# Two conditioned mixer layers with a dense and a routed feed-forward

A Trainium2 kernel in Tile, and a series of changes to it. Each change is traced through the code, then its result is given.

The kernel runs two mixer layers on 256 tokens, the first followed by a dense feed-forward and the second by eight routed experts. Each weight tile that `Parts` handles is loaded by `nc.sync` into one of six `wraw` buffers and split into a high and a low float32r part, so that `mm3` gets a precise product from three matmuls. In the expert loop `seq` pairs two experts per chunk; `Slots(e, 0)` serves an expert's first 128 tokens and `Slots(e, 1)` those beyond 128, inside `tc.If(n > 128)` blocks. A step copies the sums with `gu_out`, transposes them with `turn`, applies `gate` and `parts`, then issues `up` for the next step and `down` for this one. PSUM gives this loop banks `g0` and `g1`, two `tr` banks and the output banks; `tc.manual_schedule` keeps PE, Activation and DVE in the order of the code, and tracked tile dependencies supply the waits.

## The inputs

The reference program's inputs, by name, type and shape:

~~~text
x: float32 [1, 256, 1024]
c: float32 [1, 1024]
ada_w: float32 [2, 1024, 6144]
ada_b: float32 [2, 6144]
norm_mix_g: float32 [2, 1024]
norm_ffn_g: float32 [2, 1024]
w_in: float32 [2, 1024, 3360]
b_in: float32 [2, 3360]
cmp_pe: float32 [2, 2, 32, 64]
cmp_w1: float32 [2, 2, 2048, 128]
cmp_w2: float32 [2, 2, 128, 64]
conv_w: float32 [2, 4, 1024]
conv_b: float32 [2, 1024]
mlstm_norm_g: float32 [2, 512]
w_out: float32 [2, 1024, 1024]
ffn_w_gate: float32 [1, 1024, 2816]
ffn_w_up: float32 [1, 1024, 2816]
ffn_w_down: float32 [1, 2816, 1024]
router_w: float32 [1, 1024, 8]
moe_w_gate: float32 [1, 8, 1024, 3584]
moe_w_up: float32 [1, 8, 1024, 3584]
moe_w_down: float32 [1, 8, 3584, 1024]
final_norm_g: float32 [1024]
~~~

## The kernel

This version passes the check below. Parts that the changes do not touch are left out, as marked.

~~~python
from contextlib import ExitStack
import numpy as np
import concourse.bass as bass
import concourse.tile as tile
from concourse import mybir
from concourse._compat import with_exitstack
FT = mybir.dt.float32
FR = mybir.dt.float32r
I32 = mybir.dt.int32
U32 = mybir.dt.uint32
AF = mybir.ActivationFunctionType
OP = mybir.AluOpType
AX = mybir.AxisListType
EN = mybir.EngineType
PSUM = bass.MemoryType.PSUM
D = 1024
S = 256
KC = 8
NEG = -1e30
EPS = 1e-6
NH = 8
FF0 = 2816
FFE = 3584
NE = 8
C_GM, C_GF, C_ADA, C_BT, C_CW, C_CB, C_NG, C_PE = 0, 8, 16, 64, 80, 112, 120, 124
C_PER = 156
C_C = 2 * C_PER
C_FIN = C_C + 8
N_COLS = C_FIN + 8
SH1, SC1, G1, SH2, SC2, G2 = range(6)
@with_exitstack
def block_kernel(ctx, tc, x, cols, rows, ada_w, w_in, cmp_w1, cmp_w2, w_out,
# ... lines 33 to 35 left out
    con = ctx.enter_context(tc.tile_pool(name="con", bufs=1))
    wp = ctx.enter_context(tc.tile_pool(name="wp", bufs=1))
    sm = ctx.enter_context(tc.tile_pool(name="sm", bufs=2))
    pp = ctx.enter_context(tc.tile_pool(name="pp", bufs=1, space=PSUM))
    def bank(tag, bufs):
        return pp.tile([128, 512], FT, name=tag, tag=tag, bufs=bufs)
    turn_of = [0]
    def ring():
        turn_of[0] ^= 1
        return bank(f"g{turn_of[0]}", 1)
    def tbank():
        return bank("tr", 2)
    def sbank():
        return bank("sc", 2)
    def ybank(i):
        return bank(f"y{i}", 1)
    ct = con.tile([128, N_COLS], FT, name="ct")
    nc.sync.dma_start(ct, cols)
    xt = con.tile([128, 2, D], FT, name="xt")
    ident = con.tile([128, 128], FT, name="ident")
    ones = con.tile([128, 128], FT, name="ones")
# ... lines 57 to 59 left out
    upper = con.tile([128, 128], FT, name="upper")
# ... lines 61 to 63 left out
    mcp = mcs.enter_context(tc.tile_pool(name="mcp", bufs=1))
    sp = mcs.enter_context(tc.tile_pool(name="st", bufs=2))
    rsel = mcp.tile([64, 10], FR, name="rsel")
    rhl = mcp.tile([64, 512], FR, name="rhl")
    iota_f = con.tile([128, 128], FT, name="iota_f")
    nb = mcp.tile([128, NH, 256], FT, name="nb")
    mb = mcp.tile([128, 256], FT, name="mb")
    bc = mcp.tile([128, 2, NH, 16], FT, name="bc")
    anyc = con.tile([128, 2], FT, name="anyc")
    vmask = con.tile([128, 2, 4], FT, name="vmask")
    up64 = con.tile([128, 128], FT, name="up64")
    prow = con.tile([128, 2], FT, name="prow")
    rw = con.tile([128, KC, NE], FT, name="rw")
    rt = sp.tile([64, 512], FT, name="rt", tag="tmp")
# ... lines 78 to 80 left out
    def bias_rows():
        with tc.tile_pool(name="ini0", bufs=1) as ini:
            o6 = ini.tile([64, 10], FT, name="o6")
            o7 = ini.tile([64, 10], FT, name="o7")
# ... lines 85 to 90 left out
            rhi = ini.tile([64, 512], FR, name="rhi")
# ... lines 92 to 94 left out
    def constants():
        gp.iota(iota_f, pattern=[[1, 128]], base=1, channel_multiplier=0,
                allow_small_or_imprecise_dtypes=True)
        with tc.tile_pool(name="ini", bufs=1) as ini:
            dist = ini.tile([128, 256], FT, name="dist")
# ... lines 100 to 108 left out
            dc = ini.tile([128, 2, 16], FT, name="dc")
# ... lines 110 to 129 left out
    mhalf = con.tile([128, 8], FT, name="mhalf")
    dve.memset(mhalf, -0.5)
    csil = con.tile([128, KC], FT, name="csil")
# ... lines 133 to 135 left out
    def raw_tile(a, n):
        w = wp.tile([128, 2048], FT, name="wraw", tag="wraw", bufs=6)
        return w[:, :a * n].rearrange("p (a n) -> p a n", a=a)
    def load(src, a, n):
        v = raw_tile(a, n)
        nc.sync.dma_start(v, src)
        return v
    class Parts:
        def __init__(self, v, a, n, where=None):
            self.v, self.a, self.n = v, a, n
            self.pool, self.tag, self.bufs = where or (wp, "w", 3)
        def new(self, name):
            w = self.pool.tile([128, 2048], FR, name=name, tag=name + self.tag, bufs=self.bufs)
            return w[:, :self.a * self.n].rearrange("p (a n) -> p a n", a=self.a)
        def hi(self):
            self.wh = self.new("whi")
            act.copy(self.wh, self.v)
            return self
        def lo(self):
            self.wl = self.new("wlo")
            dve.tensor_tensor(self.wl, self.v, self.wh.bitcast(FT), op=OP.subtract)
            return self
        def both(self):
            return self.hi().lo()
    def rows_of(w, r0, a, c0, n):
        return w[r0:r0 + 128 * a, c0:c0 + n].rearrange("(a p) n -> p a n", p=128)
    def col(l, which, n=8):
        c0 = l * C_PER + which
        return ct[:, c0:c0 + n]
    adc = con.tile([128, 2, 6, KC], FT, name="adc")
    def ada(l, i, row=None, tag="acc", on_pe=None):
        box = {}
        def tile_step(k2):
            if k2 == 0:
                box["acc"] = con.tile([128, D], FT, name="acc", tag=tag, bufs=1)
# ... lines 171 to 197 left out
        def end():
# ... lines 199 to 201 left out
            g[l, i] = con.tile([128, D], FT, name="grow", tag="grow", bufs=1)
# ... lines 203 to 216 left out
    def row_of(dst, cols_, whole=None):
        box = []
        def lay():
            if whole:
                t = con.tile([128, 8, 128], FT, name="dg", tag=whole)
                box.extend([t[:, 0:4], t[:, 4:8]])
            for n in range(2):
                if not whole:
                    box.append(sp.tile([128, 4, 128], FT, name="dg", tag="tmp"))
                dve.tensor_tensor(box[n], ident[:, None, :].to_broadcast([128, 4, 128]),
                                  cols_[:, 4 * n:4 * n + 4, None].to_broadcast([128, 4, 128]), op=OP.mult)
        def total():
            for n in range(2):
                ps = tbank()
                pe.matmul(ps, ones, box[n].rearrange("p a b -> p (a b)"), start=True, stop=True)
                act.copy(dst[:, n * 512:(n + 1) * 512], ps)
        return [lay, total]
    def rms(rst, src, width):
        dve.tensor_scalar(rst, src, 1.0 / width, EPS, op0=OP.mult, op1=OP.add)
        gp.tensor_tensor(rst, rst, mhalf[:, 0:rst.shape[-1]], op=OP.pow)
    class Join:
        def __init__(self, xn, sink=None, add=None, gate=None):
            self.xn, self.sink, self.add, self.gate, self.pool = xn, sink, add, gate, None
            self.ss = sm.tile([128, 2, 2], FT, name="ss")
            self.rs = sm.tile([128, 2], FT, name="rs")
        def norm(self, t):
            self.total(t)
            self.scale(t)
        def total(self, t):
            for n in range(2):
                self.add_part(t, n)
            self.squares(t)
        def add_part(self, t, n):
            if self.add:
                sl = slice(n * 512, (n + 1) * 512)
                tmp = self.pool.tile([128, 512], FT, name=f"sg{n}") if self.pool else \
                    sp.tile([128, 512], FT, name="tmp")
                dve.tensor_tensor(tmp, self.add[t][n], self.gate[:, sl], op=OP.mult)
                dve.tensor_tensor(xt[:, t, sl], xt[:, t, sl], tmp, op=OP.add)
        def squares(self, t):
            for n in range(2):
                sl = slice(n * 512, (n + 1) * 512)
                act.activation(self.xn[t][:, sl], xt[:, t, sl], AF.Square, accum_out=self.ss[:, t, n:n + 1])
        def scale(self, t):
# ... lines 261 to 264 left out
            dve.tensor_scalar(self.xn[t], xt[:, t], r, None, op0=OP.mult)
        def turn(self, t, banks=None):
            self.pt = []
            for c4 in range(2):
                pt = banks[c4]() if banks else tbank()
                for c in range(4):
                    k = 4 * c4 + c
                    pe.transpose(pt[:, c * 128:(c + 1) * 128], self.xn[t][:, k * 128:(k + 1) * 128], ident)
                self.pt.append(pt)
            return self.pt
        def hand(self, t, pts=None, alone=False):
            rest = [self.sink(t, c4, (pts or self.pt)[c4], alone) for c4 in range(2)]
            for f in rest:
                if f:
                    f()
    def h_tiles():
        hh = con.tile([128, KC, S], FR, name="hh", tag="hh")
        hl = con.tile([128, KC, S], FR, name="hl", tag="hl")
        return hh, hl
# ... lines 284 to 292 left out
    def to_h(l, sh, sc, hh, hl):
        def sink(t, c4, pt, alone):
            h32 = sp.tile([128, 512], FT, name="h32", tag="tmp")
# ... lines 296 to 298 left out
            def split():
                (dve.tensor_copy if alone or not c4 else act.copy)(hh[:, ks, tt], hv)
                dve.tensor_tensor(hl[:, ks, tt], hv, hh[:, ks, tt].bitcast(FT), op=OP.subtract)
            return split
        return sink
    def mm3(ps, ah, al, bh, bl, start, stop):
        pe.matmul(ps, ah, bh, start=start, stop=False)
        pe.matmul(ps, al, bh, start=False, stop=False)
        pe.matmul(ps, ah, bl, start=False, stop=stop)
    GROUPS = [(2048, 288, "tok"), (0, 512, "t"), (1024, 512, "t"), (512, 512, "t"), (1536, 512, "t"),
              (2336, 512, "tok"), (2848, 512, "tok")]
    NU = 2 * len(GROUPS)
    def mixer_parts(l):
        mk = [lambda c0=c0, n=n, kq=kq: Parts(load(rows_of(w_in[l], kq * 512, 4, c0, n), 4, n), 4, n)
              for c0, n, _ in GROUPS for kq in range(2)]
        return mk + [lambda k2=k2: Parts(load(rows_of(w_out[l], k2 * 256, 2, 0, D), 2, D), 2, D)
                     for k2 in range(4)]
    def mixer(l, hh, hl, mx, first, follow, side, between, after, early_turn):
# ... lines 317 to 319 left out
        tok = mx.tile([128, 2, 288], FT, name="tok")
        gt = mx.tile([128, 2, 24], FT, name="gt")
        gtv = gt.rearrange("p t (h b) -> p t h b", b=3)
        ga = mx.tile([128, 2, 4], FT, name="ga")
        gb = mx.tile([128, 2, 4], FT, name="gb")
        qT = mx.tile([128, 4, S], FT, name="qT", tag="qT")
        kT = mx.tile([128, 2, S], FT, name="kT")
        x2 = [mx.tile([128, 3, 128], FT, name=f"x2{i}") for i in range(2)]
        w2 = mx.tile([128, 2, 64], FT, name="w2")
        kc_ = mx.tile([128, 2, 16], FT, name="kc_")
        vbd = mx.tile([128, 4, 2, 64], FT, name="vbd")
        pc = mx.tile([128, 2, NH, 16], FT, name="pc")
        pcT = mx.tile([128, S], FT, name="pcT")
        qk = mx.tile([128, 8, S], FT, name="qk", tag="qk")
        vm = mx.tile([128, 2, 512], FT, name="vm", tag="vm")
        om = mx.tile([128, 2, 512], FT, name="om", tag="om")
        mt = mx.tile([128, 2, 4], FT, name="mt")
        rs = mx.tile([128, 2, 4], FT, name="rs")
        nmt = mx.tile([128, 2, 4], FT, name="nmt")
        en = mx.tile([128, 2, 4], FT, name="en")
        ms = mx.tile([128, 2, 4], FT, name="ms")
        dm = [mx.tile([128, 384], FT, name=f"dm{h}") for h in range(4)]
# ... lines 342 to 347 left out
        def unit(p, half, ts=(0, 1)):
            g, kq = p // 2, p % 2
            c0, n, kind = GROUPS[g]
            w = ws[p]
            if kq == 0 and half != 1 and ts[0] == 0:
                st["acc"] = [ring(), ring()]
            pss = st["acc"]
            oo = range(4) if half is None else range(2 * half, 2 * half + 2)
            if kind == "t":
                for b in range(4):
                    bs = slice(b * 128, (b + 1) * 128)
                    pv = pss[b // 2][:, (b % 2) * S:(b % 2 + 1) * S]
                    for o in oo:
                        kc = 4 * kq + o
                        mm3(pv, w.wh[:, o, bs], w.wl[:, o, bs], hh[:, kc], hl[:, kc],
                            kc == 0 and b % 2 == 0, kc == KC - 1 and b % 2 == 1)
                return
            for t in ts:
                tt = slice(t * 128, (t + 1) * 128)
                for o in oo:
                    kc = 4 * kq + o
                    mm3(pss[t][:, :n], hh[:, kc, tt], hl[:, kc, tt], w.wh[:, o], w.wl[:, o], kc == 0, False)
                if kq == 1 and half != 0:
                    r = 3 * l + (c0 - 1824) // 512
                    pe.matmul(pss[t][:, :n], rsel[:, r:r + 1].to_broadcast([64, 128]), rhl[:, :n],
                              start=False, stop=True)
        def blocks():
            return [st["acc"][b // 2][:, (b % 2) * S:(b % 2 + 1) * S] for b in range(4)]
        def gates_a():
# ... lines 377 to 382 left out
            fa = sp.tile([128, 2, 4], FT, name="fa")
# ... lines 384 to 387 left out
            lf = sp.tile([128, 2, 4], FT, name="lf")
            dve.scalar_tensor_tensor(lf, fpre, 0.0, fa, op0=OP.min, op1=OP.subtract)
            st["lf"] = lf
        def gates_b():
            lf = st["lf"]
            ps = tbank()
            pe.matmul(ps[:, 0:4], upper, lf[:, 0], start=True, stop=True)
            pe.matmul(ps[:, 4:8], ones, lf[:, 0], start=True, stop=False)
# ... lines 396 to 398 left out
        def decays(h2):
            ps = tbank()
            bv = ps.rearrange("p (h s) -> p h s", h=2)
            for h in range(2):
# ... lines 403 to 407 left out
            for h in range(2):
                hd = 2 * h2 + h
                for t in range(2):
                    K = 128 * (t + 1)
# ... lines 412 to 435 left out
        def evac_conv():
            st["xq"] = []
            for b, ps in enumerate(blocks()):
                xq = mx.tile([128, S + 3], FT, name="xq", bufs=4)
# ... lines 440 to 453 left out
        def tanhs(b2):
            for i in range(2):
                th = om[:, i, :S]
                act.activation(th, qk[:, 2 * b2 + i], AF.Tanh, scale=0.5)
                st["th", i] = th
        def silus(b2):
            for i in range(2):
                blk = 2 * b2 + i
                dve.scalar_tensor_tensor(qk[:, blk], st["th", i], 1.0, qk[:, blk], op0=OP.add, op1=OP.mult)
        st["conv"] = 0
        def squeeze(i):
            ps = tbank()
            xv = x2[i].rearrange("p g n -> p (g n)")
            for m in range(16):
# ... lines 468 to 471 left out
        def squeezed():
            ps = tbank()
            pv = ps[:, 0:96].rearrange("p (i g n) -> p i g n", i=2, g=3)
            for i in range(2):
                pe.transpose(ps[:, 48 * i:48 * i + 47], st["sq", i], ident[0:47, 0:47])
            for i in range(2):
                hb = sp.tile([128, 1], FT, name="hb")
                dve.tensor_copy(hb, pv[:, i, 2, 0:1])
                hx = sp.tile([128, 2, 15], FT, name="hx")
                he = sp.tile([128, 2, 15], FT, name="he")
                dve.tensor_scalar(hx, pv[:, i, 0:2, 0:15], hb, None, op0=OP.add)
                act.activation(he, hx, AF.Tanh, scale=0.5)
                hs = sp.tile([128, 2, 16], FT, name="hs")
                gp.memset(hs, 0.0)
                st["hid", i] = hx, he, hs
        def spread_a(i):
            hx, he, hs = st["hid", i]
            dve.scalar_tensor_tensor(hs[:, :, 0:15], he, 1.0, hx, op0=OP.add, op1=OP.mult)
            if i:
                st["rep"] = sp.tile([128, 2, 4, 16], FT, name="rep", bufs=1)
                dve.tensor_copy(st["rep"], hs[:, :, None, :].to_broadcast([128, 2, 4, 16]))
        def spread_b(i):
            hx, he, hs = st["hid", i]
            ps2 = tbank()
            if i == 0:
                for g_ in range(2):
# ... lines 498 to 503 left out
            vr = sp.tile([128, 64], FT, name="vr", bufs=1)
# ... lines 505 to 508 left out
        def pooled_a():
            ps = tbank()
            pv = ps[:, :256].rearrange("p (t h n) -> p t h n", t=2, h=NH)
            for t in range(2):
                for j in range(4):
                    pe.matmul(pv[:, t, j:j + 5:4], qT[:, j, t * 128:(t + 1) * 128], kc_, start=True, stop=True)
            mc = sp.tile([128, 2, NH], FT, name="mc")
# ... lines 516 to 520 left out
        def pooled_b():
            mc = sp.tile([128, 2, NH], FT, name="mc")
# ... lines 523 to 527 left out
        def pooled_c():
            ps = tbank()
            for t in range(2):
                pe.transpose(ps[:, t * 128:(t + 1) * 128], pc[:, t].rearrange("p h n -> p (h n)"), ident)
            act.copy(pcT, ps[:, :S])
        def pooled_d():
            for j in range(4):
                pe.matmul(st["yT"][j], vbd[:, j].rearrange("p s d -> p (s d)"), pcT, start=False, stop=j % 2 == 1)
        def scores(i):
# ... lines 537 to 541 left out
            for s in range(2):
                r = slice(64 * s, 64 * s + 64)
                for t in range(2):
                    K = 128 * (t + 1)
# ... lines 546 to 548 left out
        def peaks(i):
            j = i // 2
            mxv = sp.tile([128, 2, 2], FT, name="mxv")
            sbs = [mx.tile([128, 384], FT, name="sb", bufs=4) for s in range(2)]
            for s in range(2):
                for t in range(2):
                    sl = slice(128 * t, 256 * t + 128)
                    K = 128 * (t + 1)
# ... lines 557 to 560 left out
        def exps(i):
            sbs, mxv = st["sb", i]
            den = sp.tile([128, 2, 2], FT, name="den")
# ... lines 564 to 569 left out
        def weigh(i):
# ... lines 571 to 575 left out
            for s in range(2):
                for t in range(2):
                    sl = slice(128 * t, 256 * t + 128)
                    act.activation(sbs[s][:, sl], sbs[s][:, sl], AF.Copy, scale=den[:, t, s:s + 1])
        def turn(i):
            sbs, _ = st["sb", i]
            pa, pb = tbank(), tbank()
            for t in range(2):
                for s in range(2):
                    pe.transpose(pa[:, s * 256 + t * 128:s * 256 + (t + 1) * 128],
                                 sbs[s][:, 128 * t:128 * t + 128], ident)
            for s in range(2):
                pe.transpose(pb[:, s * 128:(s + 1) * 128], sbs[s][:, 256:384], ident)
            st["pt", i] = pa, pb
        def turned(i):
            pa, pb = st["pt", i]
            pt = mx.tile([128, 768], FT, name="pt", tag="pt")
            act.copy(pt[:, 0:512], pa)
            act.copy(pt[:, 512:768], pb[:, 0:256])
            st["at", i] = pt
        def mix(i):
            j, br = i // 2, i % 2
            pt = st["at", i]
            yT = st["yT"]
            first_ = br == 0 and j % 2 == 0
            for s in range(2):
                r = slice(64 * s, 64 * s + 64)
# ... lines 603 to 609 left out
        def keep():
            yh = mx.tile([128, 4, S], FR, name="yh", tag="qT")
            yl = mx.tile([128, 4, S], FR, name="yl", tag="pt")
# ... lines 613 to 617 left out
        def link(hd):
            ps = sbank()
            for t in range(2):
                K = 128 * (t + 1)
# ... lines 622 to 624 left out
        def damp(hd):
            for t in range(2):
                sl = slice(128 * t, 256 * t + 128)
                dve.scalar_tensor_tensor(dm[hd][:, sl], st["ln", hd][:, sl], 0.25 * 128.0 ** -0.5, dm[hd][:, sl],
                                         op0=OP.mult, op1=OP.mult, accum_out=rs[:, t, hd:hd + 1])
        def flip(hd):
            ps = tbank()
            for o in range(3):
                pe.transpose(ps[:, o * 128:(o + 1) * 128], dm[hd][:, o * 128:(o + 1) * 128], ident)
            stt = mx.tile([128, 384], FT, name="sb", bufs=4)
# ... lines 635 to 645 left out
        def denom():
            dve.tensor_tensor(en, ga, mt, op=OP.add)
            act.activation(en, en, AF.Exp, scale=-1.0)
            dve.scalar_tensor_tensor(rs, rs, -1.0, rs, op0=OP.mult, op1=OP.max)
            dve.tensor_tensor(rs, rs, en, op=OP.max)
            dve.tensor_scalar(rs, rs, 2.0, None, op0=OP.mult)
            dve.reciprocal(rs, rs)
# ... lines 653 to 660 left out
        def heads_norm(t):
            hv = st["hm"][:, t].rearrange("p (h e) -> p h e", h=4)
            rms(ms[:, t], ms[:, t], 128)
            dve.tensor_tensor(hv, hv, ms[:, t, :, None].to_broadcast([128, 4, 128]), op=OP.mult)
        def heads_turn():
            st["y"].append([mx.tile([128, 4, S], FR, name="ym", tag=tag) for tag in ("vm", "om")])
            st["hp"] = []
            for h2 in range(2):
                pv = tbank().rearrange("p (h s) -> p h s", h=2)
                for h in range(2):
                    for t in range(2):
# ... lines 672 to 694 left out
        def carry2(h):
            def f():
                for hd in h:
                    carry(hd)
            return f
        def two(f, a, b):
            return lambda: (f(a), f(b))
# ... lines 702 to 709 left out
        st["bq"] = sp.tile([128, 2], FT, name="bq")
        dve.tensor_scalar(st["bq"], col(l, C_BT + 4, 2), 0.125, None, op0=OP.mult)
        for p in range(NU):
# ... lines 713 to 725 left out
            if 0 <= im < 8:
                turn(im)
            if 0 <= i < 8:
                scores(i)
# ... lines 730 to 779 left out
        hm = mx.tile([128, 2, 512], FT, name="hm", tag="qk")
# ... lines 781 to 784 left out
        def piece(p):
            ws.append(make.pop(0)())
            for f in side.get((p, "mid"), []):
                f()
# ... lines 789 to 800 left out
        if early_turn:
# ... lines 802 to 814 left out
            ws[p + 4].lo()
            join.turn(0)
            ws[p + 5].hi()
            out_unit(3, (1,))
# ... lines 819 to 836 left out
    def load_gu(wg, wu, c, kq):
        v = raw_tile(4, 512)
        nc.sync.dma_start(v[:, :, 0:256], rows_of(wg, kq * 512, 4, c * 256, 256))
        nc.sync.dma_start(v[:, :, 256:512], rows_of(wu, kq * 512, 4, c * 256, 256))
        return v
    def ffn_parts(c, kq):
        return Parts(load_gu(ffn_g[0], ffn_u[0], c, kq), 4, 512)
    def dense_ffn(hh, hl, pool, first, follow, side, between, after):
        nch = FF0 // 256
        ys = [[ybank(0), ybank(1)], [sbank(), sbank()]]
        sg, us, ds = [None] * 2, {}, {}
        st = {"g": list(first)}
        tail = []
# ... lines 850 to 856 left out
        def gu_out(t, ps):
            sg[t] = pool.tile([128, 256], FT, name="sg", bufs=4)
            act.activation(sg[t], ps[:, 0:256], AF.Silu)
            dve.tensor_tensor(sg[t], sg[t], ps[:, 256:512], op=OP.mult)
        def next_part(c, kq):
            if c < nch:
# ... lines 863 to 866 left out
        def ahead(c):
            if c == 0:
                p0 = gu_mm(0)
                between()
                gu_out(0, p0)
                a0 = next_part(1, 0).both()
            else:
                a0 = next_part(c + 1, 0).both()
                p0 = gu_mm(0)
                gu_out(0, p0)
            for f in side.get((c, "sum"), []):
                f()
            p1 = gu_mm(1)
            gu_out(1, p1)
            for f in side.get((c, "end"), []):
                f()
            if c == nch - 1:
                down_part(c)
            st["g"] = [a0, next_part(c + 1, 1).both()]
        def turn(c):
            for t in range(2):
                ps = tbank()
                for b in range(2):
                    pe.transpose(ps[:, b * 128:(b + 1) * 128], sg[t][:, b * 128:(b + 1) * 128], ident)
                us[c, t] = pool.tile([128, 2, 256], FR, name="us", bufs=4)
                act.copy(us[c, t][:, 0], ps[:, 0:256])
                dve.tensor_tensor(us[c, t][:, 1], ps[:, 0:256], us[c, t][:, 0].bitcast(FT), op=OP.subtract)
        def down_part(c):
            ds[c] = Parts(load(rows_of(ffn_d[0], c * 256, 2, 0, D), 2, D), 2, D, (pool, "d", 2)).both()
        def down(c, t):
            d, u = ds[c], us[c, t]
            for b in range(2):
                bs = slice(b * 128, (b + 1) * 128)
                for i in range(2):
                    nn = slice(i * 512, (i + 1) * 512)
                    mm3(ys[t][i], u[:, 0, bs], u[:, 1, bs], d.wh[:, b, nn], d.wl[:, b, nn],
                        c == 0 and b == 0, c == nch - 1 and b == 1)
        ahead(0)
        for c in range(nch):
            turn(c)
            if c < nch - 1:
                down_part(c)
# ... lines 909 to 922 left out
    class Final:
        def __init__(self, t, fg, xn):
            self.t, self.fg, self.xn = t, fg, xn
            self.ss = sm.tile([128, 2], FT, name="sf")
        def total(self, n):
            nn = slice(n * 512, (n + 1) * 512)
            act.activation(self.xn[:, self.t, nn], xt[:, self.t, nn], AF.Square, accum_out=self.ss[:, n:n + 1])
        def scale(self):
            self.r = r = sm.tile([128, 1], FT, name="rf")
            dve.tensor_scalar(r, self.ss[:, 0:1], 1.0 / D, EPS, op0=OP.mult, op1=OP.add)
            dve.scalar_tensor_tensor(r, self.ss[:, 1:2], 1.0 / D, r, op0=OP.mult, op1=OP.add)
            gp.tensor_tensor(r, r, mhalf[:, 0:1], op=OP.pow)
# ... lines 935 to 940 left out
    def route(mp, join, hT, pre):
        h2 = con.tile([128, 2, D], FT, name="h2", tag="hh")
        lgp = ring()
        def logits(t):
            for kc in range(KC):
                pe.matmul(lgp[:, t * 8:t * 8 + 8], hT[:, kc, t * 128:(t + 1) * 128], rw[:, kc],
                          start=kc == 0, stop=kc == KC - 1)
        def back(t):
            for n in range(2):
# ... lines 950 to 953 left out
                act.copy(h2[:, t, nn], ps)
        join.turn(0)
        join.total(1)
        join.hand(0)
# ... lines 958 to 960 left out
        back(0)
        join.turn(1)
        join.hand(1)
        logits(1)
        pre[2].hi()
        v8 = mp.tile([128, 2, 8], FT, name="v8")
        i8 = mp.tile([128, 2, 8], U32, name="i8")
# ... lines 968 to 971 left out
        idf = mp.tile([128, 2, 8], FT, name="idf")
        dve.tensor_scalar(idf, i8, 1.0, None, op0=OP.add)
        four = [128, 2, 2, NE]
        oh = mp.tile(four, FT, name="oh")
        dve.tensor_tensor(oh, iota_f[:, None, None, 0:8].to_broadcast(four),
                          idf[:, :, 0:2, None].to_broadcast(four), op=OP.is_equal)
        routed = mp.tile([128, 2, NE], FT, name="routed")
# ... lines 979 to 985 left out
        ew = mp.tile([128, 2, 2], FT, name="ew")
        sw = mp.tile([128, 2], FT, name="sw")
        dve.tensor_tensor(ew, v8[:, :, 0:2], v8[:, :, 0:1].to_broadcast([128, 2, 2]), op=OP.subtract)
        act.activation(ew, ew, AF.Exp)
        pos = con.tile([128, 2, NE], FT, name="pos")
        dve.tensor_tensor(pos, pv[:, 0], routed, op=OP.mult)
        total = mp.tile([128, NE], FT, name="total")
        dve.tensor_copy(total, pv[:, 1, 0])
        dve.tensor_tensor(total, total, pv[:, 1, 1], op=OP.add)
        twice = con.tile([128, 2, NE], FT, name="twice")
        for blk in range(2):
            dve.tensor_scalar(twice[:, blk], total, 64.5 + 128 * blk, -64.0, op0=OP.is_lt, op1=OP.mult)
        cnt = con.tile([1, NE + NE // 2], I32, name="cnt")
# ... lines 999 to 1002 left out
        comb = con.tile([128, 2, NE], FT, name="comb")
# ... lines 1004 to 1010 left out
    gu_count = [0]
    def moe_gu(e, c, kq):
        gu_count[0] += 1
        where = (hold["pool"], "x", 1) if gu_count[0] % 4 == 0 else None
        return Parts(load_gu(moe_g[0, e], moe_u[0, e], c, kq), 4, 512, where)
    def moe_d1(e, c, where=None):
        return Parts(load(rows_of(moe_d[0, e], c * 256, 2, 0, D), 2, D), 2, D, where or (hold["pool"], "d", 1))
    def moe(mp, pre, h2, pos, comb, cnt, twice, shares):
        g2r = mp.tile([128, D], FT, name="g2r")
        gs = [bank(f"g{i}", 1) for i in range(2)]
        sgs = [mp.tile([128, 512], FT, name=f"sg{i}") for i in range(2)]
        uss = [mp.tile([128, 2, 2, 128], FR, name=f"us{i}") for i in range(2)]
        oht = mp.tile([128, 2, 128], FT, name="oht")
        wohs = [mp.tile([128, 2, 128], FT, name=f"woh{i}") for i in range(2)] + [oht]
        sels = [mp.tile([128, 128], FT, name=f"sel{i}") for i in range(3)]
        wts = [mp.tile([128, S], FT, name=f"wt{i}") for i in range(3)]
        io = mp.tile([128, 128], FT, name="io")
        engs = [EN.PE, EN.Activation, EN.DVE]
        nch = FFE // 256
        xs = [mp.tile([128, KC, 2, 128], FR, name="x0", tag="x0"),
              con.tile([128, KC, 2, 128], FR, name="x2", tag="hl"),
              mp.tile([128, KC, 2, 128], FR, name="x1", tag="x1")]
        class Slots:
            def __init__(self, e, blk):
                self.e, self.blk = e, blk
                at = 2 if blk else e % 2
                self.x, self.sel, self.wt, self.woh = xs[at], sels[at], wts[at], wohs[at]
                self.g, self.sg, self.us = gs[blk], sgs[blk], uss[blk]
            def begin(self):
                if self.blk:
                    self.yo = con.tile([128, D], FT, name="yo", tag=("grow", "xn0")[self.e % 2])
                elif self.e % 2:
                    self.ys = [sbank(), sbank()]
                else:
                    self.ys = [ybank(0), ybank(1)]
            def line(self):
# ... lines 1047 to 1050 left out
                pb = sm.tile([128, 2], FT, name="pb")
                dve.tensor_scalar(pb, pos[:, :, e], -128.0, None, op0=OP.add)
                return pb
            def places(self):
                pb = self.line()
                for t in range(2):
                    dve.tensor_scalar(oht[:, t], io, pb[:, t:t + 1], None, op0=OP.is_equal)
            def sums(self):
                pr = sm.tile([128, 1], FT, name="pr")
                dve.scalar_tensor_tensor(pr, prow[:, 1:2], twice[:, self.blk, self.e:self.e + 1], prow[:, 0:1],
                                         op0=OP.mult, op1=OP.add)
                dve.tensor_scalar(self.sel, io, pr, None, op0=OP.is_equal)
            def weighted(self):
                pb = self.line()
                for t in range(2):
                    dve.tensor_scalar(self.woh[:, t], io, pb[:, t:t + 1], comb[:, t, self.e:self.e + 1],
                                      op0=OP.is_equal, op1=OP.mult)
            def gather_mm(self, c4):
                pv = tbank().rearrange("p (c s) -> p c s", c=4)
                for c in range(4):
                    k = slice((4 * c4 + c) * 128, (4 * c4 + c + 1) * 128)
                    for t in range(2):
                        pe.matmul(pv[:, c], h2[:, t, k], oht[:, t], start=t == 0, stop=t == 1)
                return pv
            def gather_out(self, c4, pv):
                sl = slice(4 * c4, 4 * c4 + 4)
                act.copy(self.x[:, sl, 0], pv)
                dve.tensor_tensor(self.x[:, sl, 1], pv, self.x[:, sl, 0].bitcast(FT), op=OP.subtract)
            def weights(self):
                ps = tbank()
                for t in range(2):
                    pe.transpose(ps[:, t * 128:(t + 1) * 128], self.woh[:, t], ident)
                act.copy(self.wt, ps[:, :S])
            def gather(self):
                self.places()
                self.sums()
                pvs = [self.gather_mm(c4) for c4 in range(2)]
                for c4 in range(2):
                    self.gather_out(c4, pvs[c4])
            def gu_mm(self, half, ws):
                for kc in range(KC):
                    w = ws[kc // 4]
                    wh, wl = w.wh[:, kc % 4], w.wl[:, kc % 4]
                    x = self.x[:, kc]
                    if half:
                        xm = x.rearrange("p z s -> p (z s)")[:, 64:192]
                        pe.matmul(self.g, xm, wh, start=kc == 0, stop=False)
                        pe.matmul(self.g, xm, wl, start=False, stop=kc == KC - 1)
                    else:
                        mm3(self.g, x[:, 0], x[:, 1], wh, wl, kc == 0, kc == KC - 1)
            def gu_out(self):
                act.copy(self.sg, self.g)
            def turn(self):
                self.tp = tbank()
                for b in range(4):
                    sl = slice(b * 128, (b + 1) * 128)
                    pe.matmul(self.tp[:, sl], self.sg[:, sl], self.sel, start=True, stop=True)
            def gate(self):
                self.hid = mp.tile([128, 256], FT, name="hid", bufs=1)
                act.activation(self.hid, self.tp[:, 0:256], AF.Silu)
                dve.tensor_tensor(self.hid, self.hid, self.tp[:, 256:512], op=OP.mult)
            def parts(self):
                hv = self.hid.rearrange("p (b s) -> p b s", b=2)
                act.copy(self.us[:, :, 0], hv)
                dve.tensor_tensor(self.us[:, :, 1], hv, self.us[:, :, 0].bitcast(FT), op=OP.subtract)
            def down_mm(self, half, wd, first, last):
                wh, wl = wd.wh, wd.wl
                for b in range(2):
                    u = self.us[:, b]
                    for i in range(2):
                        nn = slice(i * 512, (i + 1) * 512)
                        f, l = first and b == 0, last and b == 1
                        if half:
                            um = u.rearrange("p z s -> p (z s)")[:, 64:192]
# ... lines 1125 to 1135 left out
            def take(self):
                if not self.blk:
                    self.yo = con.tile([128, D], FT, name="yo", tag="acc")
                for n in range(2):
                    nn = slice(n * 512, (n + 1) * 512)
                    dve.tensor_tensor(self.yo[:, nn], self.yo[:, nn] if self.blk else self.ys[n], g2r[:, nn], op=OP.mult)
            def scatter_mm(self, t, n):
                ps = tbank()
                pe.matmul(ps, self.wt[:, t * 128:(t + 1) * 128], self.yo[:, n * 512:(n + 1) * 512],
                          start=True, stop=True)
                return ps
            def scatter_add(self, t, n, ps):
                nn = slice(n * 512, (n + 1) * 512)
                dve.tensor_tensor(xt[:, t, nn], xt[:, t, nn], ps, op=OP.add)
            def piece(self, q):
                self.scatter_add(q // 2, q % 2, self.scatter_mm(q // 2, q % 2))
        n_of, first_of, second_of, both_of = {}, {}, {}, {}
        def count(i, most=S):
            return nc.values_load(cnt[0:1, i:i + 1], engines=engs, min_val=0, max_val=most)
        def begin(p):
            for e in (2 * p, 2 * p + 1):
                n_of[e] = count(e)
                first_of.setdefault(e, Slots(e, 0))
                second_of[e] = Slots(e, 1)
            both_of[p] = count(NE + p)
        def on_pe(n, at, body):
            with tc.If(n > at) as cmp:
                body(False)
            with cmp.Else():
                body(True)
        def up(e, ws):
            n, s0, s1 = n_of[e], first_of[e], second_of[e]
            with tc.If(n > 64) as cmp:
                s0.gu_mm(False, ws)
                with tc.If(n > 128):
                    on_pe(n, 192, lambda half: s1.gu_mm(half, ws))
            with cmp.Else():
                s0.gu_mm(True, ws)
        def down(e, c, wd):
            n, s0, s1 = n_of[e], first_of[e], second_of[e]
            with tc.If(n > 64) as cmp:
                s0.down_mm(False, wd, c == 0, c == nch - 1)
                with tc.If(n > 128):
                    s1.ys = [tbank(), tbank()]
                    on_pe(n, 192, lambda half: s1.down_mm(half, wd, True, True))
                    s1.collect(c == 0)
            with cmp.Else():
                s0.down_mm(True, wd, c == 0, c == nch - 1)
        def late(e):
            s1 = second_of[e]
            with tc.If(n_of[e] > 128):
                s1.weighted()
                s1.weights()
                s1.take()
                for q in range(4):
                    s1.piece(q)
        ws = pre[0:2]
        first = first_of[0] = Slots(0, 0)
# ... lines 1194 to 1205 left out
        begin(0)
        with tc.If(n_of[0] > 128):
            second_of[0].gather()
        up(0, ws)
        first_of[1].places()
        pre[4].both()
        seq = [(2 * p + i, c) for p in range(NE // 2) for c in range(nch) for i in range(2)]
        pieces, takes, gathers, seconds, lates, ready, prepare = {}, {}, {}, {}, {}, {}, {}
# ... lines 1214 to 1230 left out
                         (b, end + 1), (b, end + 2), (b, end + 3), (b, end + 4)]
            else:
                spots = [(a, end - 1)] * 4
            for q, (e, at) in enumerate(spots):
                pieces.setdefault(at, []).append((e, q % 4))
        for k, (e, c) in enumerate(seq):
            more = k + 1 < len(seq)
            en, cn = seq[k + 1] if more else (None, None)
            n, s0, s1 = n_of[e], first_of[e], second_of[e]
            if c == 0:
                s0.begin()
                s1.begin()
            ws = [None, None]
            if k == 0:
                ws = pre[2:4]
            elif more:
                ws[0] = moe_gu(en, cn, 0).both()
            s0.gu_out()
            comes = first_of[gathers[k]] if k in gathers else None
            if comes:
                pvs = [comes.gather_mm(c4) for c4 in range(2)]
            else:
                s0.turn()
            if k in takes:
                first_of[takes[k]].take()
            if more and not ws[1]:
                ws[1] = moe_gu(en, cn, 1).both()
            if comes:
                for c4 in range(2):
                    comes.gather_out(c4, pvs[c4])
                s0.turn()
            s0.gate()
            wd = moe_d1(e, c).both() if k else pre[4]
            s0.parts()
            if c == 4:
                s0.weights()
            for who, q in pieces.get(k, []):
                first_of[who].piece(q)
            with tc.If(n > 128):
                s1.gu_out()
                s1.turn()
                s1.gate()
                s1.parts()
                if more and cn:
                    with tc.If(both_of[e // 2] > 128):
                        second_of[en].gather()
            if k in lates:
                late(lates[k])
            if more:
                if cn == 0:
                    with tc.If(n_of[en] > 128):
                        second_of[en].gather()
                up(en, ws)
            down(e, c, wd)
            if k == 12:
                for f in row_of(g2r, adc[:, 1, G2], "acc"):
                    f()
            if k in ready:
# ... lines 1289 to 1291 left out
                r.weighted()
            if c == nch - 3 and e % 2 and e + 1 < NE:
                begin(e // 2 + 1)
            if k in prepare:
# ... lines 1296 to 1301 left out
        late(last)
        s0.take()
        xn = con.tile([128, 2, D], FT, name="xn", tag="hh")
        fin = [Final(t, fg, xn) for t in range(2)]
        for t in range(2):
            for n in range(2):
                s0.scatter_add(t, n, s0.scatter_mm(t, n))
                fin[t].total(n)
            if t == 0:
# ... lines 1311 to 1323 left out
    def before(q):
        return q + 1, "mid"
    def joiner(gate, mod=None):
        def make(add):
            join = Join([con.tile([128, D], FT, name="xn", tag=tag) for tag in ("xn0", "acc")], None, add, g[gate])
# ... lines 1329 to 1333 left out
    def rest(join):
        return lambda: (join.turn(1), join.hand(1))
    def pairs(f, *a):
        return [lambda kq=kq: f(*a, kq) for kq in range(2)]
# ... lines 1338 to 1346 left out
    with tc.tile_pool(name="n0", bufs=1) as n0:
        j0 = Join([n0.tile([128, D], FT, name=f"xn{t}") for t in range(2)], to_h(0, SH1, SC1, hh, hl))
        for t in range(2):
            j0.norm(t)
        turned = [j0.turn(0, [lambda: ybank(0), lambda: ybank(1)]), j0.turn(1, [sbank, sbank])]
    shift = ada(0, SH1, on_pe=1)
    for f in shift[:-1]:
        f()
    first = [mk() for mk in mixer_parts(0)[0:2]]
    first[0].both()
    shift[-1]()
    first[1].hi()
    j0.hand(0, turned[0])
    first[1].lo()
    with tc.tile_pool(name="m0", bufs=1) as mx:
# ... lines 1362 to 1366 left out
    with tc.tile_pool(name="ff", bufs=1) as ff:
# ... lines 1368 to 1370 left out
        j2, first = dense_ffn(*j1.h, ff, first, mixer_parts(1)[0:2], side, rest(j1), joiner((0, G2), (1, SH1, SC1)))
    j2.turn(0)
    j2.add_part(1, 0)
    j2.add_part(1, 1)
# ... lines 1375 to 1377 left out
    with tc.tile_pool(name="m1", bufs=1) as mx:
        side = spread_over([(1, SH2), (1, G2)], [0, 1, 2, 4, 5, 8, 8, 9], before, before)
        def gate_row(step):
            if step == 0:
                g[1, G1] = con.tile([128, D], FT, name="grow", tag="grow")
                hold["row"] = row_of(g[1, G1], adc[:, 1, G1])
            hold["row"][step]()
        side.setdefault(9, []).append(lambda: gate_row(0))
        side.setdefault((12, "mid"), []).append(lambda: gate_row(1))
        j3, pre = mixer(1, *j2.h, mx, first, pairs(moe_gu, 0, 0), side, rest(j2), joiner((1, G1)), False)
    pre.append(moe_gu(1, 0, 0))
    order.__exit__(None, None, None)
    mcs.close()
    with tc.tile_pool(name="mp", bufs=1) as mp:
        hold["pool"] = j3.pool = mp
        with tc.manual_schedule(engines={EN.PE, EN.Activation, EN.DVE}):
            hT = mp.tile([128, KC, S], FT, name="hT", tag="x1")
            def sink(t, c4, pt, alone):
                modulated(lambda c: hT[:, 4 * c4 + c, t * 128:(t + 1) * 128], pt, 1, SH2, SC2, c4, c4)
            j3.sink = sink
            routing = route(mp, j3, hT, pre)
            pre.append(moe_gu(1, 0, 1))
            pre.append(moe_d1(0, 0))
            moe(mp, pre, *routing)
def _layout(inputs):
    f = {k: np.asarray(v) for k, v in inputs.items()}
    def colz(v):
        return v.reshape(-1, 128).T
# ... lines 1406 to 1412 left out
    order = np.concatenate([t_part, tok])
    parts = []
    for l in range(2):
        ab = f["ada_b"][l].reshape(6, 1024)
        parts += [colz(f["norm_mix_g"][l]), colz(f["norm_ffn_g"][l])]
        parts += [colz(ab[i]) for i in range(6)]
        parts += [colz(f["b_in"][l][t_part])]
        parts += [colz(f["conv_w"][l, i]) for i in range(4)]
        parts += [colz(f["conv_b"][l]), colz(f["mlstm_norm_g"][l])]
        parts += [colz(f["cmp_pe"][l, i].reshape(-1)) for i in range(2)]
    parts += [colz(f["c"][0]), colz(f["final_norm_g"])]
    brow = np.zeros((10, 512), np.float32)
    for l in range(2):
# ... lines 1426 to 1432 left out
    return {
        "x": f["x"].reshape(256, 1024),
        "cols": np.concatenate(parts, axis=1),
        "rows": brow,
        "ada_w": f["ada_w"],
# ... lines 1438 to 1449 left out
def kernel(**inputs):
# ... lines 1451 to 1457 left out
    for name, a in _layout(inputs).items():
        a = _np.ascontiguousarray(a)
        arrays[f"in_{name}_dram"] = a
        args.append(nc.dram_tensor(f"in_{name}_dram", a.shape, _mybir.dt.from_np(a.dtype), kind="ExternalInput").ap())
    args.append(nc.dram_tensor("out_0_dram", (256, 1024), _mybir.dt.float32, kind="ExternalOutput").ap())
    with _tile.TileContext(nc) as tc:
        block_kernel(tc, *args)
    r = _run(nc, [arrays], core_ids=[0])
    return r.results[0]["out_0_dram"].reshape(1, 256, 1024)
~~~

## The check

Each version is built for the chip and then run in the instruction-level simulator with its race detector on. The run must end, and the outputs must be finite and agree with the reference within bounds. A version can fail by a data race (a PSUM bank conflict among them), a semaphore race, a deadlock, NaN or inf, wrong values, a read of memory that it has not written, or a refusal by the build. The simulator fills memory that was never written with NaN and refuses most reads of bytes that still belong to an earlier tile. Tile gives a tile its slot at its first write; tiles of one tag take their slots in the order in which the code first writes them, while other ready work may be reordered; a deadlock over slots is found when the kernel is built.

## Change 1, to the kernel above

~~~diff
--- before.py
+++ after.py
@@ -1101,12 +1101,11 @@
             def gu_out(self):
                 act.copy(self.sg, self.g)
             def turn(self):
-                self.tp = tbank()
                 for b in range(4):
                     sl = slice(b * 128, (b + 1) * 128)
                     pe.matmul(self.tp[:, sl], self.sg[:, sl], self.sel, start=True, stop=True)
             def gate(self):
-                self.hid = mp.tile([128, 256], FT, name="hid", bufs=1)
+                self.hid = self.sg[:, 0:256]
                 act.activation(self.hid, self.tp[:, 0:256], AF.Silu)
                 dve.tensor_tensor(self.hid, self.hid, self.tp[:, 256:512], op=OP.mult)
             def parts(self):
@@ -1240,17 +1239,26 @@
             if c == 0:
                 s0.begin()
                 s1.begin()
+            def turns():
+                s0.tp = tbank()
+                s0.turn()
+                s1.tp = tbank()
+                with tc.If(n > 128):
+                    s1.gu_out()
+                    s1.turn()
             ws = [None, None]
             if k == 0:
                 ws = pre[2:4]
             elif more:
-                ws[0] = moe_gu(en, cn, 0).both()
+                ws[0] = moe_gu(en, cn, 0)
             s0.gu_out()
+            if more and k:
+                ws[0].both()
             comes = first_of[gathers[k]] if k in gathers else None
             if comes:
                 pvs = [comes.gather_mm(c4) for c4 in range(2)]
             else:
-                s0.turn()
+                turns()
             if k in takes:
                 first_of[takes[k]].take()
             if more and not ws[1]:
@@ -1258,22 +1266,20 @@
             if comes:
                 for c4 in range(2):
                     comes.gather_out(c4, pvs[c4])
-                s0.turn()
+                turns()
             s0.gate()
+            with tc.If(n > 128):
+                s1.gate()
+                s1.parts()
+                if more and cn:
+                    with tc.If(both_of[e // 2] > 128):
+                        second_of[en].gather()
             wd = moe_d1(e, c).both() if k else pre[4]
             s0.parts()
             if c == 4:
                 s0.weights()
             for who, q in pieces.get(k, []):
                 first_of[who].piece(q)
-            with tc.If(n > 128):
-                s1.gu_out()
-                s1.turn()
-                s1.gate()
-                s1.parts()
-                if more and cn:
-                    with tc.If(both_of[e // 2] > 128):
-                        second_of[en].gather()
             if k in lates:
                 late(lates[k])
             if more:
~~~

The change makes `hid` a view of `sg`, takes both `tp` banks in a new `turns()`, moves `s1`'s work ahead of `s0.parts`, and splits `ws[0]` after `s0.gu_out`. Two things are to be checked: whether the `s1.tp` bank first written in one `tc.If(n > 128)` stays held until `s1.gate` in the next, and whether each `sg` keeps `hid` intact until its `parts` has read it.

`s1.tp = tbank()` is first written by the matmuls of `s1.turn` in the first `tc.If(n > 128)` and last read by `s1.gate` in the second. A `tc.If` is scheduled as one unit that may be skipped, so a bank taken before the second block and read in it is given back only after it. The bank does stay held for `s1.gate`, and it stays held for the rest of that block too.

The block also contains `with tc.If(both_of[e // 2] > 128):` around `second_of[en].gather()`. Its `pvs` list issues both `gather_mm` calls before any `gather_out`, so that body uses 2 `tr` banks, and the tag has 2. At `k = 0` `cn` is 0 and the inner block is absent. At `k = 1` `seq[2]` is `(0, 1)`: the inner block waits for 2 free banks, `s1.tp` holds 1, that bank returns after the outer block, and the outer block contains the inner one. The circle is closed.

`sgs[0]` and `sgs[1]` are separate buffers, and once `gate` has written `hid`, each is rewritten only by the next `gu_out` of the same `blk`, which comes after `parts`, so `hid` survives.

Verdict: it deadlocks.

Result: the version deadlocked.

~~~text
DeadlockException: Deadlock detected!
Tile tr_5603 (needed by I-5594, BassTileConditionalBlock from kernel.py::1275) is waiting for a slot of tag 'tr' (without tag= or offset=, a tile's tag is its name) of pool 'pp' (bufs=2); only 1 of that tag's slots is held (by tr_5573), but this control-flow block can't start until as many are free as its body uses.
If the tiles on a line above must be live at the same time, raise bufs= for their tag or give some of them another tag.
  line 1469, in kernel: with _tile.TileContext(nc) as tc:
~~~

## Change 2, to the kernel above

~~~diff
--- before.py
+++ after.py
@@ -1106,7 +1106,7 @@
                     sl = slice(b * 128, (b + 1) * 128)
                     pe.matmul(self.tp[:, sl], self.sg[:, sl], self.sel, start=True, stop=True)
             def gate(self):
-                self.hid = mp.tile([128, 256], FT, name="hid", bufs=1)
+                self.hid = self.sg[:, 0:256]
                 act.activation(self.hid, self.tp[:, 0:256], AF.Silu)
                 dve.tensor_tensor(self.hid, self.hid, self.tp[:, 256:512], op=OP.mult)
             def parts(self):
~~~

The change drops the separate `hid` tile and lets `gate` write its result into the first 256 columns of `self.sg`. Two things are to be checked: whether all four matmuls of `turn` have read `self.sg` before `gate` overwrites those columns, and whether `parts` has read `self.hid` before the next `gu_out` that writes the same `sgs` buffer.

`turn` reads `self.sg` in four slices of 128 columns: matmuls 0 and 1 read columns 0 to 255, matmuls 2 and 3 read 256 to 511. The first instruction of `gate` reads `self.tp[:, 0:256]`, which matmuls 0 and 1 produce, and writes columns 0 to 255 of `sg`. It therefore waits at least for the matmuls that read the columns it overwrites. Columns 256 to 511 are never overwritten by `gate`, and the multiply waits for matmuls 2 and 3 because it reads `self.tp[:, 256:512]`.

`parts` reads `self.hid` in one Activation copy and one DVE subtract, as 2 groups of 128 columns, which the 256-column view supplies. The next writer of `sgs[0]` is `s0.gu_out` of the following step, written after `s0.parts`. For `sgs[1]` the order `gu_out`, `turn`, `gate`, `parts` stands inside one block per step. `hid` and `sg` are now one tile, so the tracked write-after-read makes that `gu_out` wait for both readers. The single `hid` slot is gone, and nothing waits for it.

Verdict: it passes the check.

Result: the version passed the check.

## Change 3, to the kernel above

~~~diff
--- before.py
+++ after.py
@@ -1240,17 +1240,24 @@
             if c == 0:
                 s0.begin()
                 s1.begin()
+            def turns():
+                s0.turn()
+                with tc.If(n > 128):
+                    s1.gu_out()
+                    s1.turn()
             ws = [None, None]
             if k == 0:
                 ws = pre[2:4]
             elif more:
-                ws[0] = moe_gu(en, cn, 0).both()
+                ws[0] = moe_gu(en, cn, 0)
             s0.gu_out()
+            if more and k:
+                ws[0].both()
             comes = first_of[gathers[k]] if k in gathers else None
             if comes:
                 pvs = [comes.gather_mm(c4) for c4 in range(2)]
             else:
-                s0.turn()
+                turns()
             if k in takes:
                 first_of[takes[k]].take()
             if more and not ws[1]:
@@ -1258,22 +1265,20 @@
             if comes:
                 for c4 in range(2):
                     comes.gather_out(c4, pvs[c4])
-                s0.turn()
+                turns()
             s0.gate()
+            with tc.If(n > 128):
+                s1.gate()
+                s1.parts()
+                if more and cn:
+                    with tc.If(both_of[e // 2] > 128):
+                        second_of[en].gather()
             wd = moe_d1(e, c).both() if k else pre[4]
             s0.parts()
             if c == 4:
                 s0.weights()
             for who, q in pieces.get(k, []):
                 first_of[who].piece(q)
-            with tc.If(n > 128):
-                s1.gu_out()
-                s1.turn()
-                s1.gate()
-                s1.parts()
-                if more and cn:
-                    with tc.If(both_of[e // 2] > 128):
-                        second_of[en].gather()
             if k in lates:
                 late(lates[k])
             if more:
~~~

The change adds `turns()`, which issues `s1.gu_out` and `s1.turn` right after `s0.turn`, puts `s1.gate` and `s1.parts` ahead of `s0.parts`, and splits `ws[0]` after `s0.gu_out`. Two things are to be checked: whether the `tbank()` tile that `s1.turn` fills stays held from one `tc.If` to the next, and whether the single `hid` slot is free when `s1.gate` first writes it.

`s1.turn` takes its `tr` bank in the first `tc.If(n > 128)` and `s1.gate` reads it in the second, so the bank stays held between them. This carries a fault of its own: the nested `gather` uses both `tr` banks while this one is held. That nested block needs `cn` above 0, and at `k = 0` `seq[1]` is `(1, 0)`, so step 0 meets the other place first.

There `s0.gate` takes the only `hid` slot (`bufs=1`). Its last readers are the copy and the subtract of `s0.parts`, now written after the block with `s1.gate`. `s1.gate` calls `mp.tile` for a second `hid`, so the block cannot start until the slot is free. `s0.parts` frees it, but Activation and DVE follow the order of the code, and `s0.parts` stands behind the block. One slot has two claimants and neither can move.

The `nc.sync` loads run on: steps 1 and 2 load three raw tiles each, fill the 6 `wraw` buffers whose splits are behind the block, and step 3's load waits as well.

Verdict: it deadlocks.

Result: the version deadlocked.

~~~text
DeadlockException: Deadlock detected!
Tile wraw_5972 (needed by I-5973, InstDMACopy from kernel.py::839) is waiting for a slot of tag 'wraw' (without tag= or offset=, a tile's tag is its name) of pool 'wp' (bufs=6); all of that tag's slots are held by wraw_5562, wraw_5582, wraw_5629, wraw_5767, wraw_5787, wraw_5834.
Tile hid_5384 (needed by I-5383, BassTileConditionalBlock from kernel.py::1270) is waiting for a slot of tag 'hid' (without tag= or offset=, a tile's tag is its name) of pool 'mp' (bufs=1); all of that tag's slots are held by hid_5380.
If the tiles on a line above must be live at the same time, raise bufs= for their tag or give some of them another tag.
  line 1468, in kernel: with _tile.TileContext(nc) as tc:
~~~

## Change 4, to the kernel above

~~~diff
--- before.py
+++ after.py
@@ -1101,7 +1101,6 @@
             def gu_out(self):
                 act.copy(self.sg, self.g)
             def turn(self):
-                self.tp = tbank()
                 for b in range(4):
                     sl = slice(b * 128, (b + 1) * 128)
                     pe.matmul(self.tp[:, sl], self.sg[:, sl], self.sel, start=True, stop=True)
@@ -1240,17 +1239,26 @@
             if c == 0:
                 s0.begin()
                 s1.begin()
+            def turns():
+                s0.tp = tbank()
+                s0.turn()
+                with tc.If(n > 128):
+                    s1.gu_out()
+                    s1.tp = s1.g
+                    s1.turn()
             ws = [None, None]
             if k == 0:
                 ws = pre[2:4]
             elif more:
-                ws[0] = moe_gu(en, cn, 0).both()
+                ws[0] = moe_gu(en, cn, 0)
             s0.gu_out()
+            if more and k:
+                ws[0].both()
             comes = first_of[gathers[k]] if k in gathers else None
             if comes:
                 pvs = [comes.gather_mm(c4) for c4 in range(2)]
             else:
-                s0.turn()
+                turns()
             if k in takes:
                 first_of[takes[k]].take()
             if more and not ws[1]:
@@ -1258,22 +1266,20 @@
             if comes:
                 for c4 in range(2):
                     comes.gather_out(c4, pvs[c4])
-                s0.turn()
+                turns()
             s0.gate()
+            with tc.If(n > 128):
+                s1.gate()
+                s1.parts()
+                if more and cn:
+                    with tc.If(both_of[e // 2] > 128):
+                        second_of[en].gather()
             wd = moe_d1(e, c).both() if k else pre[4]
             s0.parts()
             if c == 4:
                 s0.weights()
             for who, q in pieces.get(k, []):
                 first_of[who].piece(q)
-            with tc.If(n > 128):
-                s1.gu_out()
-                s1.turn()
-                s1.gate()
-                s1.parts()
-                if more and cn:
-                    with tc.If(both_of[e // 2] > 128):
-                        second_of[en].gather()
             if k in lates:
                 late(lates[k])
             if more:
~~~

The change moves `s1`'s turn, gate and parts ahead of `s0.parts`, lets `s1.turn` write into `s1.g` instead of a `tbank()`, and splits `ws[0]` after `s0.gu_out`. Two things are to be checked: whether the single `hid` slot is free when `s1.gate` first writes it, and whether `s1.gu_out` has finished reading `s1.g` before `s1.turn` overwrites it.

`gate` still calls `mp.tile([128, 256], FT, name="hid", bufs=1)`. At `k = 0` `s0.gate` writes the first `hid` and takes the one slot; its last readers are the two instructions of `s0.parts`. The block with `s1.gate` now stands before them and needs a `hid` of its own. The block waits for the slot, the slot waits for `s0.parts`, and `s0.parts` waits for the block, because `tc.manual_schedule` holds Activation and DVE to the written order. One slot, two live tiles: the circle cannot open.

Loads on `nc.sync` are outside that order. Steps 1 and 2 each load two `moe_gu` tiles and one `moe_d1` tile, which fills the 6 `wraw` buffers; their splits are behind the stuck block, so the load of step 3 waits too.

`s1.gu_out` reads all of `s1.g` into `sg`, and each matmul of `s1.turn` reads `sg` before it writes `s1.g`, so the copy is finished first. The four matmuls use disjoint columns with `start=True` and accumulate nothing. That place is sound, but the build stops at `hid`.

Verdict: it deadlocks.

Result: the version deadlocked.

~~~text
DeadlockException: Deadlock detected!
Tile wraw_5969 (needed by I-5970, InstDMACopy from kernel.py::839) is waiting for a slot of tag 'wraw' (without tag= or offset=, a tile's tag is its name) of pool 'wp' (bufs=6); all of that tag's slots are held by wraw_5561, wraw_5580, wraw_5627, wraw_5765, wraw_5784, wraw_5831.
Tile hid_5383 (needed by I-5382, BassTileConditionalBlock from kernel.py::1271) is waiting for a slot of tag 'hid' (without tag= or offset=, a tile's tag is its name) of pool 'mp' (bufs=1); all of that tag's slots are held by hid_5379.
If the tiles on a line above must be live at the same time, raise bufs= for their tag or give some of them another tag.
  line 1469, in kernel: with _tile.TileContext(nc) as tc:
~~~

## Change 5, to the kernel above

~~~diff
--- before.py
+++ after.py
@@ -1244,8 +1244,10 @@
             if k == 0:
                 ws = pre[2:4]
             elif more:
-                ws[0] = moe_gu(en, cn, 0).both()
+                ws[0] = moe_gu(en, cn, 0)
             s0.gu_out()
+            if more and k:
+                ws[0].both()
             comes = first_of[gathers[k]] if k in gathers else None
             if comes:
                 pvs = [comes.gather_mm(c4) for c4 in range(2)]
~~~

The change keeps the load of `ws[0]` where it was and moves its split by `both()` to just after `s0.gu_out`. Two things are to be checked: whether `ws[0]` has `wh` and `wl` on every step, the first included, before `up(en, ws)` reads them, and whether the `whi` and `wlo` slots can still be obtained in the new order of writes.

For `k` above 0 with `more` true, the `elif more:` branch sets `ws[0] = moe_gu(en, cn, 0)`, and `if more and k:` then calls `ws[0].both()`, which sets `wh` and `wl`. The two conditions select the same steps. At `k = 0` `ws` is `pre[2:4]`, which the diff leaves as it was, and `k` being 0 skips the call. On the last step `more` is false, `ws[0]` is `None`, and `up` is not issued. Every `up(en, ws)` finds both parts.

One `moe_gu` part in four goes to tag `x`; the other three rotate through the 3 slots of `w`. With two parts per step, a split takes slots that an `up` two steps earlier read last. Those matmuls precede it in the code and need nothing from this step. `s0.gu_out` writes the fixed tile `sg`, takes no slot, and waits only for work that stands before it, such as the preceding `up` and the previous `turn`, which read `sg`. `ws[0]` is still split before `ws[1]`, so the order of first writes in `whi` and `wlo` is unchanged, and no other raw load comes between its load and its split.

Verdict: it passes the check.

Result: the version passed the check.

## Change 6, on top of change 5

This one passes the check and is taken as given; later changes start from it.

~~~diff
--- before.py
+++ after.py
@@ -1240,6 +1240,11 @@
             if c == 0:
                 s0.begin()
                 s1.begin()
+            def turns():
+                s0.turn()
+                with tc.If(n > 128):
+                    s1.gu_out()
+                    s1.turn()
             ws = [None, None]
             if k == 0:
                 ws = pre[2:4]
~~~

## Change 7, on top of change 6

~~~diff
--- before.py
+++ after.py
@@ -1101,12 +1101,11 @@
             def gu_out(self):
                 act.copy(self.sg, self.g)
             def turn(self):
-                self.tp = tbank()
                 for b in range(4):
                     sl = slice(b * 128, (b + 1) * 128)
                     pe.matmul(self.tp[:, sl], self.sg[:, sl], self.sel, start=True, stop=True)
             def gate(self):
-                self.hid = mp.tile([128, 256], FT, name="hid", bufs=1)
+                self.hid = self.sg[:, 0:256]
                 act.activation(self.hid, self.tp[:, 0:256], AF.Silu)
                 dve.tensor_tensor(self.hid, self.hid, self.tp[:, 256:512], op=OP.mult)
             def parts(self):
@@ -1241,9 +1240,11 @@
                 s0.begin()
                 s1.begin()
             def turns():
+                s0.tp = tbank()
                 s0.turn()
                 with tc.If(n > 128):
                     s1.gu_out()
+                    s1.tp = s1.g
                     s1.turn()
             ws = [None, None]
             if k == 0:
@@ -1257,7 +1258,7 @@
             if comes:
                 pvs = [comes.gather_mm(c4) for c4 in range(2)]
             else:
-                s0.turn()
+                turns()
             if k in takes:
                 first_of[takes[k]].take()
             if more and not ws[1]:
@@ -1265,8 +1266,14 @@
             if comes:
                 for c4 in range(2):
                     comes.gather_out(c4, pvs[c4])
-                s0.turn()
+                turns()
             s0.gate()
+            with tc.If(n > 128):
+                s1.gate()
+                s1.parts()
+                if more and cn:
+                    with tc.If(both_of[e // 2] > 128):
+                        second_of[en].gather()
             wd = moe_d1(e, c).both() if k else pre[4]
             s0.parts()
             if c == 4:
~~~

The change calls `turns()` in place of `s0.turn()`, puts `s1.tp` in `s1.g`, makes `hid` a view of `sg`, and adds a block with `s1.gate` and `s1.parts` before `s0.parts`. Two things are to be checked: whether `s1.g` holds the sums from `up` at every `s1.gu_out` of a step, and whether `s0.parts` reads `s0.hid` before `s0.sg` is rewritten.

`turns()` now runs in every step. In its block `s1.gu_out` copies the sums from `up` out of `s1.g`, then `s1.tp = s1.g` aims `s1.turn` at that same bank, and its four matmuls overwrite all 512 columns. The new block's `s1.gate` and `s1.parts` fill `uss[1]` properly.

The old block below `pieces` is still there and issues `s1.gu_out`, `s1.turn`, `s1.gate` and `s1.parts` again. No `up` lies between the two copies; `up(en, ws)` comes after the old block. The second `s1.gu_out` therefore copies turned data, with hidden units on the partitions, and the second `s1.turn` turns it back and applies `self.sel` once more. `s1.parts` then overwrites `self.us` with this, and `down` multiplies it. Every expert with `n > 128` gets finite but wrong contributions for its tokens beyond 128.

`s0.hid` lies in `sgs[0]`, while the `s1` blocks write `sgs[1]`; the next write of `sgs[0]` is the next step's `s0.gu_out`, after `s0.parts`. That place holds and does not repair the first.

Verdict: it gives wrong values.

Result: the version gave wrong values.

~~~text
output 0 (1, 256, 1024): relative error 1.139e-01 (under 2e-2 is asked for); farthest at (0, 221, 242): -0.4179553687572479 for 1.8118003606796265
~~~

## Change 8, on top of change 6

~~~diff
--- before.py
+++ after.py
@@ -1106,7 +1106,7 @@
                     sl = slice(b * 128, (b + 1) * 128)
                     pe.matmul(self.tp[:, sl], self.sg[:, sl], self.sel, start=True, stop=True)
             def gate(self):
-                self.hid = mp.tile([128, 256], FT, name="hid", bufs=1)
+                self.hid = self.sg[:, 0:256]
                 act.activation(self.hid, self.tp[:, 0:256], AF.Silu)
                 dve.tensor_tensor(self.hid, self.hid, self.tp[:, 256:512], op=OP.mult)
             def parts(self):
@@ -1241,9 +1241,11 @@
                 s0.begin()
                 s1.begin()
             def turns():
+                s0.tp = tbank()
                 s0.turn()
                 with tc.If(n > 128):
                     s1.gu_out()
+                    s1.tp = s1.g
                     s1.turn()
             ws = [None, None]
             if k == 0:
@@ -1257,7 +1259,7 @@
             if comes:
                 pvs = [comes.gather_mm(c4) for c4 in range(2)]
             else:
-                s0.turn()
+                turns()
             if k in takes:
                 first_of[takes[k]].take()
             if more and not ws[1]:
@@ -1265,22 +1267,20 @@
             if comes:
                 for c4 in range(2):
                     comes.gather_out(c4, pvs[c4])
-                s0.turn()
+                turns()
             s0.gate()
+            with tc.If(n > 128):
+                s1.gate()
+                s1.parts()
+                if more and cn:
+                    with tc.If(both_of[e // 2] > 128):
+                        second_of[en].gather()
             wd = moe_d1(e, c).both() if k else pre[4]
             s0.parts()
             if c == 4:
                 s0.weights()
             for who, q in pieces.get(k, []):
                 first_of[who].piece(q)
-            with tc.If(n > 128):
-                s1.gu_out()
-                s1.turn()
-                s1.gate()
-                s1.parts()
-                if more and cn:
-                    with tc.If(both_of[e // 2] > 128):
-                        second_of[en].gather()
             if k in lates:
                 late(lates[k])
             if more:
~~~

The change makes `hid` a view of `sg`, calls `turns()` with new `tp` assignments while `turn` keeps its own `tbank()`, and moves `s1`'s work ahead of `s0.parts`. Two things are to be checked: whether the bank that `s1.turn` writes in one `tc.If` stays held until `s1.gate` in the next, and whether each `sg` keeps `hid` intact until its `parts` has read it.

`turn` still opens with `self.tp = tbank()`, so the assignments in `turns()` are overwritten: `s1.tp = s1.g` is replaced by a `tr` bank inside the first `tc.If(n > 128)`. `s1.gate` reads that bank in the second one. Each `tc.If` is scheduled as a unit that may be skipped, so a bank taken before the second block and read in it returns only once that whole block is over. It stays held through it.

Inside that block, `with tc.If(both_of[e // 2] > 128):` runs `second_of[en].gather()`, whose `pvs` list takes two `tr` banks before either `gather_out`. The tag has `bufs=2`. Step 0 omits this inner block, since `seq[1]` is `(1, 0)` and `cn` is 0. Step 1 has `cn` equal to 1: the inner block needs 2 free banks, 1 is `s1.tp`, `s1.tp` is freed after the outer block, and the outer block cannot end before the inner one starts. Neither can proceed.

`s0.hid` is in `sgs[0]` and `s1.hid` in `sgs[1]`; only the next `gu_out` of the same `blk` rewrites either, after its `parts`. That place is sound.

Verdict: it deadlocks.

Result: the version deadlocked.

~~~text
DeadlockException: Deadlock detected!
Tile tr_5605 (needed by I-5596, BassTileConditionalBlock from kernel.py::1276) is waiting for a slot of tag 'tr' (without tag= or offset=, a tile's tag is its name) of pool 'pp' (bufs=2); only 1 of that tag's slots is held (by tr_5577), but this control-flow block can't start until as many are free as its body uses.
If the tiles on a line above must be live at the same time, raise bufs= for their tag or give some of them another tag.
  line 1470, in kernel: with _tile.TileContext(nc) as tc:
~~~
